# A change to a kernel

A Trainium2 kernel in Tile. Each change is traced through the code before it is run; then its result is given, and at the end why.

## The inputs

From the reference program:

~~~python
D_MODEL = 1024
BATCH = 1
SEQ = 1024
DEPTH = 2
MEM_LEN = 256
Q_BLOCK = 128
MAX_GROUPS = 8
N_BRANCHES = 4
BRANCH_WIDTH = 256
MLA_HEADS = 4
MLA_NOPE = 64
MLA_ROPE = 32
MLA_V = 64
MLA_Q_RANK = 384
MLA_KV_RANK = 256
ROPE_THETA = 10000.0
SB_HEADS = 4
SB_HEAD_DIM = 64
FOX_HEADS = 4
FOX_HEAD_DIM = 64
MEM_HEADS = 4
MEM_HEAD_DIM = 64
MERGE_RANK = 128
RMS_EPS = 1e-6
LN_EPS = 1e-5
DEEPNORM_ALPHA = (2 * DEPTH) ** 0.25
DEEPNORM_BETA = (8 * DEPTH) ** -0.25
IN_SPLITS = (
    MLA_Q_RANK,
    MLA_KV_RANK,
    MLA_ROPE,
    3 * SB_HEADS * SB_HEAD_DIM,
    3 * FOX_HEADS * FOX_HEAD_DIM,
    FOX_HEADS,
    MEM_HEADS * MEM_HEAD_DIM,
    N_BRANCHES * BRANCH_WIDTH,
    MERGE_RANK,
)
IN_WIDTH = sum(IN_SPLITS)
kernel_name = "hybrid_mla_stickbreak_fox_memory_deepnorm"
_drawn_inputs = setup_inputs
def setup_inputs(seed: int = 0) -> dict:
    key = jax.random.key(seed)
    ks = jax.random.split(key, 16)
    f32 = jnp.float32
    def nrm(k, shape, scale):
        return jax.random.normal(k, shape, f32) * scale
    x = nrm(ks[0], (BATCH, SEQ, D_MODEL), 1.0)
    mem = nrm(ks[1], (BATCH, MEM_LEN, D_MODEL), 1.0)
    offsets = jax.random.randint(ks[2], (BATCH, 1), 0, 4096, dtype=jnp.int32)
    positions = (jnp.arange(SEQ, dtype=jnp.int32)[None, :] + offsets).astype(jnp.int32)
    w_in = nrm(ks[3], (DEPTH, D_MODEL, IN_WIDTH), D_MODEL ** -0.5)
    mla_q_norm = 1.0 + nrm(ks[4], (DEPTH, MLA_Q_RANK), 0.02)
    mla_w_qb = nrm(ks[5], (DEPTH, MLA_Q_RANK, MLA_HEADS * (MLA_NOPE + MLA_ROPE)), MLA_Q_RANK ** -0.5)
    mla_kv_norm = 1.0 + nrm(ks[6], (DEPTH, MLA_KV_RANK), 0.02)
    mla_w_kvb = nrm(ks[7], (DEPTH, MLA_KV_RANK, MLA_HEADS * (MLA_NOPE + MLA_V)), MLA_KV_RANK ** -0.5)
    fox_forget_bias = jax.random.uniform(ks[8], (DEPTH, FOX_HEADS), f32, 1.0, 4.0)
    w_mem_kv = nrm(ks[9], (DEPTH, D_MODEL, 2 * MEM_HEADS * MEM_HEAD_DIM), D_MODEL ** -0.5)
    w_merge_up = nrm(ks[10], (DEPTH, MERGE_RANK, N_BRANCHES * D_MODEL), MERGE_RANK ** -0.5)
    w_branch = nrm(ks[11], (DEPTH, N_BRANCHES, BRANCH_WIDTH, D_MODEL), BRANCH_WIDTH ** -0.5 * DEEPNORM_BETA)
    w_out = nrm(ks[12], (DEPTH, D_MODEL, D_MODEL), D_MODEL ** -0.5 * DEEPNORM_BETA)
    ln_gain = 1.0 + nrm(ks[13], (DEPTH, D_MODEL), 0.02)
    ln_bias = nrm(ks[14], (DEPTH, D_MODEL), 0.02)
    return {"x": x, "mem": mem, "positions": positions, "w_in": w_in,
            "mla_q_norm": mla_q_norm, "mla_w_qb": mla_w_qb,
            "mla_kv_norm": mla_kv_norm, "mla_w_kvb": mla_w_kvb,
            "fox_forget_bias": fox_forget_bias, "w_mem_kv": w_mem_kv,
            "w_merge_up": w_merge_up, "w_branch": w_branch, "w_out": w_out,
            "ln_gain": ln_gain, "ln_bias": ln_bias}
def setup_inputs(seed=0):
    import zlib
    import numpy as np
    out = dict(_drawn_inputs(seed))
    spreads = {}
    factors = {'mem': 7.113,
     'mla_q_norm': 8.0,
     'mla_w_qb': 6.643,
     'mla_kv_norm': 8.0,
     'mla_w_kvb': 5.13,
     'fox_forget_bias': 4.014,
     'w_mem_kv': 6.679}
    for name, (base, spread) in spreads.items():
        noise = np.random.default_rng([zlib.crc32(name.encode()), seed]).standard_normal(out[name].shape)
        drawn = base * np.exp(spread * noise) if base else spread * noise
        out[name] = __import__('jax').numpy.asarray(drawn.astype(out[name].dtype))
    for name, factor in factors.items():
        out[name] = (out[name] * factor).astype(out[name].dtype)
    return out
~~~

## The kernel

This version passes the check below. Parts that the changes do not touch are left out, as marked.

~~~python
from contextlib import ExitStack
import numpy as np
import concourse.bass as bass
import concourse.tile as tile
from concourse import mybir
from concourse._compat import with_exitstack
from concourse.masks import make_identity
F32 = mybir.dt.float32
F32R = mybir.dt.float32r
I32 = mybir.dt.int32
AF = mybir.ActivationFunctionType
ALU = mybir.AluOpType
AX = mybir.AxisListType
PSUM = bass.MemoryType.PSUM
DRAM = bass.MemoryType.DRAM
P = 128
D = 1024
S = 1024
DEPTH = 2
NB = S // P
KT = D // P
MEM = 256
QR, KVR, ROPE = 384, 256, 32
HALF = 512
BIG = float(2.0**100)
ALPHA = float((2 * DEPTH) ** 0.25)
# ... lines 27 to 34 left out
TWO_PI = 2.0 * np.pi
ALL = slice(0, P)
def two_pi_parts():
    parts, rest = [], TWO_PI
    for bits in (8, 9, 10):
        e = int(np.floor(np.log2(rest)))
        q = 2.0 ** (e - bits + 1)
        c = np.floor(rest / q) * q
        parts.append(float(c))
        rest -= c
    parts.append(float(np.float32(rest)))
    return parts
@with_exitstack
def decoder_trunk(ctx: ExitStack, tc: tile.TileContext, x, mem, positions, w_in, mla_q_norm, mla_w_qb,
                  mla_kv_norm, mla_w_kvb, fox_forget_bias, w_mem_kv, w_merge_up, w_branch, w_out,
                  ln_gain, ln_bias, out, dump=None):
    nc = tc.nc
    act, dve, pool, pe = nc.scalar, nc.vector, nc.gpsimd, nc.tensor
    cp = ctx.enter_context(tc.tile_pool(name="cp", bufs=1))
    up = ctx.enter_context(tc.tile_pool(name="up", bufs=64))
    wp = ctx.enter_context(tc.tile_pool(name="wp", bufs=7))
    rp = ctx.enter_context(tc.tile_pool(name="rp", bufs=3))
    hp = ctx.enter_context(tc.tile_pool(name="hp", bufs=4))
    tp = ctx.enter_context(tc.tile_pool(name="tp", bufs=2))
    sp = ctx.enter_context(tc.tile_pool(name="sp", bufs=8))
    psc = ctx.enter_context(tc.tile_pool(name="psc", bufs=2, space=PSUM))
    pst = ctx.enter_context(tc.tile_pool(name="pst", bufs=2, space=PSUM))
    psj = ctx.enter_context(tc.tile_pool(name="psj", bufs=2, space=PSUM))
    dp = ctx.enter_context(tc.tile_pool(name="dp", bufs=1, space=DRAM))
    uid = [0]
    def nm(s):
        uid[0] += 1
        return f"{s}_{uid[0]}"
    def U(s, dt=F32R):
        return up.tile([P, HALF], dt, tag="U", name=nm(s))
    def W(s):
        return wp.tile([P, S], F32, tag="W", name=nm(s))
    def TMP(s="tmp"):
        return tp.tile([P, HALF], F32, tag="tmp", name=nm(s))
    def SM(s, n=1):
        return sp.tile([P, 16], F32, tag="sm", name=nm(s))[:, :n]
    def PJ(s="pj"):
        return psj.tile([P, HALF], F32, tag="pj", name=nm(s))
    def PT(s="pt"):
        return pst.tile([P, HALF], F32, tag="pt", name=nm(s))
    def PS(s="sc"):
        return psc.tile([P, S], F32, tag="sc", name=nm(s))
    def f(ap):
        return ap.bitcast(F32)
    def split_evac(src, h, l, scale=None):
        if scale is None:
            act.copy(h, src)
            dve.tensor_tensor(l, src, f(h), ALU.subtract)
        else:
            act.activation(h, src, AF.Copy, scale=scale)
            dve.scalar_tensor_tensor(l, src, scale, f(h), ALU.mult, ALU.subtract)
    def split_pool(src, h, l):
        pool.tensor_scalar(h, src, 1.0, 1.0, ALU.mult, ALU.mult)
        pool.tensor_tensor(l, src, f(h), ALU.subtract)
    ident = cp.tile([P, P], F32, name="ident")
    make_identity(nc, ident)
    ident_r = cp.tile([P, P], F32R, name="ident_r")
    act.copy(ident_r, ident)
    mask = cp.tile([P, S], F32, name="mask")
    pool.memset(mask, 0.0)
    pool.affine_select(mask[:, S - P:], mask[:, S - P:], [[-1, P]], ALU.is_ge, -BIG, base=0, channel_multiplier=1)
    strict = cp.tile([P, P], F32, name="strict")
    pool.memset(strict, 0.0)
    pool.affine_select(strict, strict, [[-1, P]], ALU.is_gt, -BIG, base=0, channel_multiplier=1)
    strict_r = cp.tile([P, P], F32R, name="strict_r")
    act.copy(strict_r, strict)
    ones = cp.tile([P, P], F32, name="ones")
    pool.memset(ones, 1.0)
    tri = cp.tile([P, P], F32, name="tri")
    pool.affine_select(tri, ones, [[1, P]], ALU.is_ge, 0.0, base=0, channel_multiplier=-1)
    pos_i = cp.tile([P, NB], I32, name="pos_i")
    nc.sync.dma_start(pos_i, positions.rearrange("o (b p) -> p (o b)", p=P), allow_slow_non_contiguous=True)
    pos_f = cp.tile([P, NB], F32, name="pos_f")
    dve.tensor_copy(pos_f, pos_i)
    inv = cp.tile([P, 16], F32, name="inv")
    freqs = (10000.0 ** (-np.arange(0, ROPE, 2, dtype=np.float64) / ROPE)).astype(np.float32)
    for j in range(16):
        pool.memset(inv[:, j:j + 1], float(freqs[j]))
    cosT = cp.tile([P, NB, 16], F32, name="cosT")
    sinT = cp.tile([P, NB, 16], F32, name="sinT")
    ang = wp.tile([P, NB, 16], F32, tag="W", name="ang")
    turns = wp.tile([P, NB, 16], F32, tag="W", name="turns")
# ... lines 122 to 125 left out
    for dst, shift in ((sinT, 0.0), (cosT, 0.25)):
        dve.tensor_scalar(turns, ang, float(1.0 / TWO_PI), shift, ALU.mult, ALU.add)
        dve.tensor_scalar(turns, turns, magic, 1.0, ALU.add, ALU.mult)
        dve.tensor_scalar(turns, turns, -magic, 1.0, ALU.add, ALU.mult)
        prev = ang
        for c in parts:
            dve.scalar_tensor_tensor(dst, turns, -c, prev, ALU.mult, ALU.add)
            prev = dst
        if shift:
            dve.tensor_scalar(dst, dst, float(TWO_PI * shift), 1.0, ALU.add, ALU.mult)
        dve.tensor_scalar(dst, dst, 3.1415925, -3.1415925, ALU.min, ALU.max)
        act.activation(dst, dst, AF.Sin)
    xs = dp.tile([S, D], F32, name="xs")
    ckv_d = dp.tile([S, KVR], F32, name="ckv_d")
    cq_d = dp.tile([QR, S], F32, name="cq_d")
    y_d = dp.tile([2 * KVR, S], F32, name="y_d")
    def rsqrt(dst, m, n):
        t = SM("rs_t", n)
        act.activation(t, m, AF.Ln)
        act.activation(dst, t, AF.Exp, scale=-0.5)
        dve.tensor_tensor(t, dst, dst, ALU.mult)
        dve.tensor_tensor(t, t, m, ALU.mult)
        dve.tensor_scalar(t, t, -0.5, 1.5, ALU.mult, ALU.add)
        dve.tensor_tensor(dst, dst, t, ALU.mult)
    xT = {}
    def transpose_x(half, tiles):
        for k in range(KT):
            ps = PT("xtp")
            for t in range(4):
                pe.transpose(ps[:, t * P:(t + 1) * P], tiles[t](k), ident)
            h, l = U("xTh"), U("xTl")
            split_evac(ps, h, l)
            xT[(k, half)] = (h, l)
    def wload(src, nk, c0, cols, queue=None):
        v = src.rearrange("(k p) c -> p k c", p=P)
        res = []
        per = HALF // cols
        for k0 in range(0, nk, per):
            n = min(per, nk - k0)
            raw = rp.tile([P, HALF], F32, tag="wr", name=nm("wr"))[:, :n * cols].rearrange("p (k c) -> p k c", c=cols)
            nc.sync.dma_start(raw, v[:, k0:k0 + n, c0:c0 + cols])
            wh = hp.tile([P, HALF], F32R, tag="wh", name=nm("wh"))[:, :n * cols].rearrange("p (k c) -> p k c", c=cols)
            wl = hp.tile([P, HALF], F32R, tag="wl", name=nm("wl"))[:, :n * cols].rearrange("p (k c) -> p k c", c=cols)
            split_pool(raw, wh, wl)
            for k in range(n):
                res.append((wh[:, k, :], wl[:, k, :]))
        return res
    def wload_u(src, nk, c0, cols, tag):
        res = []
        for k in range(nk):
            raw = rp.tile([P, HALF], F32, tag="wr", name=nm("wr"))[:, :cols]
            nc.sync.dma_start(raw, src[k * P:(k + 1) * P, c0:c0 + cols])
            wh, wl = U(tag + "h")[:, :cols], U(tag + "l")[:, :cols]
            split_pool(raw, wh, wl)
            res.append((wh, wl))
        return res
    def passes(ps, stat, mov, nk):
        for k in range(nk):
            (ah, al), (bh, bl) = stat[k], mov[k]
            pe.matmul(ps, ah, bh, start=k == 0, stop=False)
            pe.matmul(ps, ah, bl, start=False, stop=False)
            pe.matmul(ps, al, bh, start=False, stop=k == nk - 1)
            yield
    pending = []
    class Stream:
        def __init__(self):
            self.todo = []
            self.ready = []
        def add(self, src, nk, c0, cols=P):
            self.todo.append((src, nk, c0, cols))
        def pull(self):
            if self.todo:
                self.ready.append(wload(*self.todo.pop(0)))
        def get(self):
            if not self.ready:
                self.pull()
            r = self.ready.pop(0)
            self.pull()
            return r
    st = Stream()
    def xmov(half):
        return [xT[(k, half)] for k in range(KT)]
    def proj(evac):
        w = st.get()
        for half in range(2):
            ps = PJ()
            yield from passes(ps, w, xmov(half), KT)
            evac(ps, half)
    def stack_pair(dst, scale, order="hl"):
        def evac(ps, half):
            a, b = U("opA"), U("opB")
            for t, r0 in ((a, 0), (b, 64)):
                lo = 64 - r0
                act.activation(t[r0:r0 + 64, :], ps[r0:r0 + 64, :], AF.Copy, scale=scale)
                dve.scalar_tensor_tensor(t[lo:lo + 64, :], ps[r0:r0 + 64, :], scale, f(t[r0:r0 + 64, :]),
                                         ALU.mult, ALU.subtract)
            dst[0].append(a)
            dst[1].append(b)
        return evac
    def v_from_T(vT, nblk):
# ... lines 226 to 237 left out
        return v
    def stream_qkv(base, pair):
        for i in range(3):
            st.add(w_in_l[0], KT, base + 256 * i + pair * P)
    def pair_qkv(op, scale):
        op["q"], op["k"] = ([], []), ([], [])
        yield from proj(stack_pair(op["q"], scale))
        yield from proj(stack_pair(op["k"], 1.0))
        vT = [None, None]
        def evac(ps, half):
            vT[half] = U("vT", F32)
            act.copy(vT[half], ps)
        yield from proj(evac)
        op["v"] = v_from_T(vT, NB)
        yield
    def swapped(q, head, qg):
        s2 = tp.tile([P, 256], F32R, tag="s2", name=nm("s2"), bufs=3)
        src = q[head][qg // 2][:, (qg % 2) * 256:(qg % 2) * 256 + 256]
        nc.sync.dma_start(f(s2[0:64, :]), f(src[64:128, :]))
        nc.sync.dma_start(f(s2[64:128, :]), f(src[0:64, :]))
        return s2
    class Unit:
        def __init__(self, op, head, qg, kind, aux=None):
            self.op, self.head, self.qg, self.kind, self.aux = op, head, qg, kind, aux
            self.p = []
        def prep(self):
            self.s2 = swapped(self.op["q"], self.head, self.qg)
        def qk(self, ps, off, i, keys, w):
            op, h, qg = self.op, self.head, self.qg
            c = (qg % 2) * 256 + i * P
            s1 = op["q"][h][qg // 2][:, c:c + P]
            s2 = self.s2[:, i * P:(i + 1) * P]
            sbm = self.kind == "sb"
            for c0 in range(0, w, HALF):
                n = min(HALF, w - c0)
                o = ps[:, off + c0:off + c0 + n]
                kk = keys(c0 // HALF)[:, :n]
                last = c0 + n == w
                pe.matmul(o, s1, kk, start=True, stop=False)
                fin = self.kind != "mla" and not (sbm and last)
                pe.matmul(o, s2, kk, start=False, stop=fin)
                if self.kind == "mla":
                    pe.matmul(o, op["qpe"][h][qg // 2][:, c:c + P], op["kpe"][c0 // HALF][:, :n], start=False, stop=True)
                if sbm and last:
                    pe.matmul(ps[:, off + w - P:off + w], ident_r, strict_r, start=False, stop=True)
        def scores(self):
            op, h = self.op, self.head
            if self.kind == "mem":
                ps = PS()
                for i in range(2):
                    self.qk(ps, i * MEM, i, lambda c: op["k"][h], MEM)
                    yield
                v3 = ps[:, :HALF].rearrange("p (i k) -> p i k", i=2)
                mx = SM("mx", 2)
                dve.tensor_reduce(mx, v3, AX.X, ALU.max, negate=True)
                p = W("p")
                sm = SM("sm", 2)
                for i in range(2):
                    act.activation(p[:, i * MEM:(i + 1) * MEM], ps[:, i * MEM:(i + 1) * MEM], AF.Exp,
                                   bias=mx[:, i:i + 1], accum_out=sm[:, i:i + 1])
                dve.reciprocal(sm, sm)
                for i in range(2):
                    pool.tensor_scalar(p[:, i * MEM:(i + 1) * MEM], p[:, i * MEM:(i + 1) * MEM], sm[:, i:i + 1], 1.0,
                                       ALU.mult, ALU.mult)
                    self.p.append(p[:, i * MEM:(i + 1) * MEM])
                return
            for i in range(2):
                qb = 2 * self.qg + i
                w = (qb + 1) * P
                ps = PS()
                self.qk(ps, 0, i, lambda c: op["k"][h][c], w)
                yield
                if self.kind == "sb":
                    rt, nt, lt = W("rt"), W("nt"), W("lt")
                    rt, nt, lt = rt[:, :w], nt[:, :w], lt[:, :w]
                    act.activation(nt, ps[:, :w], AF.Abs, scale=0.5)
                    dve.tensor_scalar(rt, ps[:, :w], 0.0, 1.0, ALU.max, ALU.mult)
                    act.activation(lt, nt, AF.Exp, scale=-2.0)
                    act.activation(lt, lt, AF.Ln, bias=1.0)
                    pool.tensor_tensor(nt, rt, nt, ALU.subtract)
                    dve.tensor_tensor_scan(lt[:, ::-1], rt[:, ::-1], lt[:, ::-1], 0.0, ALU.add, ALU.add)
                    dve.scalar_tensor_tensor(nt, nt, 2.0, lt, ALU.mult, ALU.subtract)
                    act.activation(nt, nt, AF.Exp)
                    self.p.append(nt)
                    continue
                p = W("p")[:, :w]
                if self.kind == "fox":
                    ckb, c_nat, hg = self.aux()
                    pool.tensor_scalar(p, ckb[:, :w], -1.0, c_nat[:, qb, hg:hg + 1], ALU.mult, ALU.add)
                    pool.affine_select(p[:, w - P:], p[:, w - P:], [[-1, P]], ALU.is_ge, -BIG, base=0, channel_multiplier=1)
                    bias = p
                else:
                    bias = mask[:, S - w:]
                mx, sm = SM("mx"), SM("sm")
                dve.tensor_tensor_reduce(out=p, in0=ps[:, :w], in1=bias, scale=-1.0, scalar=3.0e38, op0=ALU.add,
                                         op1=ALU.min, accum_out=mx)
                act.activation(p, p, AF.Exp, bias=mx, scale=-1.0, accum_out=sm)
                dve.reciprocal(sm, sm)
                pool.tensor_scalar(p, p, sm, 1.0, ALU.mult, ALU.mult)
                self.p.append(p)
        def chunks(self):
            if self.kind == "mem":
                return [[(0, 0, 0), (1, 1, 0)]]
            g = self.qg
            return [[(2 * j, 0, 0), (2 * j + 1, 1, 0)] for j in range(g)] + [[(2 * g, 1, 0), (2 * g + 1, 0, 1)]]
        def values(self):
            chs = self.chunks()
            y = PJ("y")[:, :256]
            held = []
            def av(j):
                ph, pl = held[j]
                seq = [(b, s, q0, ph) for b, s, q0 in chs[j]] + [(b, s, q0, pl) for b, s, q0 in reversed(chs[j])]
                for n, (b, s, q0, src) in enumerate(seq):
                    pe.matmul(y[:, q0 * P:256], self.op["v"][b][:, self.head, :], src[:, s * 256 + q0 * P:s * 256 + 256],
                              start=j == 0 and n == 0, stop=j == len(chs) - 1 and n == len(seq) - 1)
            for j, ch in enumerate(chs):
                pt = PT()
                lo = HALF
                for b, s, q0 in ch:
                    for i in range(q0, 2):
                        c = s * 256 + i * P
                        lo = min(lo, c)
                        pe.transpose(pt[:, c:c + P], self.p[i][:, b * P:(b + 1) * P], ident)
                ph = tp.tile([P, HALF], F32R, tag="ph", name=nm("ph"))
                pl = tp.tile([P, HALF], F32R, tag="pl", name=nm("pl"))
                split_evac(pt[:, lo:], ph[:, lo:], pl[:, lo:])
                held.append((ph, pl))
                yield
                if j:
                    av(j - 1)
                    yield
            av(len(chs) - 1)
            yt = self.op["y"][self.qg // 2]
            c = (self.qg % 2) * 256
            r0 = 64 * self.head
            t = TMP("yc")
            act.copy(t[r0:r0 + 64, :256], y[64 - r0:128 - r0, :])
            dve.tensor_tensor(yt[r0:r0 + 64, c:c + 256], y[r0:r0 + 64, :], t[r0:r0 + 64, :256], ALU.add)
            yield
    def chain(*gens):
        for g in gens:
            yield from g
    def drain(g):
        for _ in g:
            pass
    def steps(g, n):
        for _ in range(n):
            if next(g, 0) == 0:
                return
    def run(units, filler, total):
        order = []
        for u in units:
            order.append(u)
        gaps = sum(len(u.chunks()) * 2 + 2 for u in units)
        done = [0, 0]
        def gap():
            done[0] += 1
            want = done[0] * total // gaps
            steps(filler, want - done[1])
            done[1] = want
        for u in order[:2]:
            u.prep()
        prev = None
        for i, u in enumerate(order + [None]):
            if u is not None:
                if i + 2 < len(order):
                    order[i + 2].prep()
                for _ in u.scores():
                    gap()
            if prev is not None:
                for _ in prev.values():
                    gap()
            prev = u
        drain(filler)
    w_in_l = [None]
    def x_tiles(src, half):
        tiles = []
        for t in range(4):
            hs = []
            r = (half * 4 + t) * P
            xt = W("xn")
            nc.sync.dma_start(xt, src[r:r + P, :])
            tiles.append(lambda k, xt=xt: xt[:, k * P:(k + 1) * P])
        return tiles
    for half in range(2):
        transpose_x(half, x_tiles(x[0], half))
    for layer in range(DEPTH):
        w_in_l[0] = w_in[layer]
        last_layer = layer == DEPTH - 1
        xsrc = x[0] if layer == 0 else xs
        nc.scalar.preload_act_table_set("natural_log_exp_and_others")
        wA = []
        for k in range(KT):
            raw = rp.tile([P, HALF], F32, tag="wr", name=nm("wr"))[:, :292]
            nc.sync.dma_start(raw[:, :288], w_in[layer, k * P:(k + 1) * P, QR:QR + 288])
            nc.sync.dma_start(raw[:, 288:292], w_in[layer, k * P:(k + 1) * P, FF0:FF0 + 4])
            wh, wl = U("wAh")[:, :292], U("wAl")[:, :292]
            split_pool(raw, wh, wl)
            wA.append((wh, wl))
        stream_qkv(FOX0, 0)
        st.pull()
        ckv = [U("ckv", F32).rearrange("p (b c) -> p b c", b=2) for _ in range(4)]
        kpn = tp.tile([P, NB, ROPE], F32, tag="kpn", name=nm("kpn"), bufs=1)
        fn = tp.tile([P, NB, 4], F32, tag="fn", name=nm("fn"), bufs=1)
        ssk = SM("ssk", NB)
        for b in range(NB):
            ps = PJ("pA")
            toks = [tuple(t[:, (b % 4) * P:(b % 4) * P + P] for t in xT[(k, b // 4)]) for k in range(KT)]
            drain(passes(ps[:, :292], toks, wA, KT))
# ... lines 447 to 449 left out
            junk = TMP("junk")
            dve.tensor_tensor_reduce(out=junk[:, :256], in0=ckv[b // 2][:, b % 2, :], in1=ckv[b // 2][:, b % 2, :], scale=1.0,
                                     scalar=0.0, op0=ALU.mult, op1=ALU.add, accum_out=ssk[:, b:b + 1])
        del wA
        fb = tp.tile([P, 4], F32, tag="fb", name=nm("fb"), bufs=1)
        nc.sync.dma_start(fb, fox_forget_bias[layer].partition_broadcast(P))
        for h in range(4):
            dve.tensor_scalar(fn[:, :, h], fn[:, :, h], fb[:, h:h + 1], 1.0, ALU.add, ALU.mult)
        lf = tp.tile([P, NB, 4], F32, tag="lf", name=nm("lf"), bufs=1)
        act.activation(lf, fn, AF.Abs)
        act.activation(lf, lf, AF.Exp, scale=-1.0)
        act.activation(lf, lf, AF.Ln, bias=1.0)
        dve.tensor_scalar(fn, fn, 0.0, 1.0, ALU.min, ALU.mult)
        dve.tensor_tensor(lf, fn, lf, ALU.subtract)
        ps = PT("cum")
        lff = lf.rearrange("p b h -> p (b h)")
        pe.matmul(ps[:, 0:32], tri, lff, start=True, stop=True)
        pe.matmul(ps[:, 64:96], ones, lff, start=True, stop=True)
        c_nat = tp.tile([P, NB, 4], F32, tag="cn", name=nm("cn"), bufs=1)
        pre = tp.tile([P, NB, 4], F32, tag="pre", name=nm("pre"), bufs=1)
        tot = ps[:, 64:96].rearrange("p (b h) -> p b h", h=4)
        dve.memset(pre[:, 0, :], 0.0)
        for b in range(1, NB):
            dve.tensor_tensor(pre[:, b, :], tot[:, b - 1, :], pre[:, b - 1, :], ALU.add)
        dve.tensor_tensor(c_nat, ps[:, 0:32].rearrange("p (b h) -> p b h", h=4), pre, ALU.add)
        rk = SM("rk", NB)
        dve.tensor_scalar(ssk, ssk, 1.0 / KVR, 1e-6, ALU.mult, ALU.add)
        rsqrt(rk, ssk, NB)
        for b in range(NB):
            pool.tensor_scalar(ckv[b // 2][:, b % 2, :], ckv[b // 2][:, b % 2, :], rk[:, b:b + 1], 1.0, ALU.mult, ALU.mult)
            if b % 2:
                nc.sync.dma_start(ckv_d[(b - 1) * P:(b + 1) * P, :].rearrange("(b p) c -> p b c", p=P), ckv[b // 2])
        del ckv
        rot = tp.tile([P, NB, ROPE], F32, tag="rot", name=nm("rot"), bufs=1)
        rt2 = tp.tile([P, NB, 16], F32, tag="rt2", name=nm("rt2"), bufs=1)
        def rope(dst, src, cs, sn, t, mul):
            x1, x2 = src[..., 0:16], src[..., 16:32]
            mul(dst[..., 0:16], x1, cs, ALU.mult)
            mul(t, x2, sn, ALU.mult)
            mul(dst[..., 0:16], dst[..., 0:16], t, ALU.subtract)
            mul(dst[..., 16:32], x1, sn, ALU.mult)
            mul(t, x2, cs, ALU.mult)
            mul(dst[..., 16:32], dst[..., 16:32], t, ALU.add)
        rope(rot, kpn, cosT, sinT, rt2, pool.tensor_tensor)
        def ckb_for(hg):
            ps = PS("ckp")
            for b in range(NB):
                pe.transpose(ps[:, b * P:(b + 1) * P], c_nat[:, b, hg:hg + 1].broadcast_to((P, P)), ident)
            t = W("ckb")
            act.copy(t, ps)
            return t
        def fox_units(op, pair):
            us = []
            for h in range(2):
                cell = []
                def aux(h=h, cell=cell):
                    if not cell:
                        cell.append(ckb_for(2 * pair + h))
                    return cell[0], c_nat, 2 * pair + h
                us += [Unit(op, h, g, "fox", aux) for g in range(4)]
            return us
        def new_op():
            return {"y": [U("y", F32), U("y", F32)]}
        def units(op, kind):
            return [Unit(op, h, g, kind) for h in range(2) for g in range(4)]
        ys = {}
        fox = [{}, {}]
        sb = [{}, {}]
        mr = [None, None]
        def evac_mr(ps, half):
            mr[half] = U("mr", F32)
            act.copy(mr[half], ps)
        gq = tp.tile([P, 3], F32, tag="gq", name=nm("gq"), bufs=1)
        gk = tp.tile([P, 2], F32, tag="gk", name=nm("gk"), bufs=1)
        nc.sync.dma_start(gq, mla_q_norm[layer].rearrange("(k p) -> p k", p=P), allow_slow_non_contiguous=True)
        nc.sync.dma_start(gk, mla_kv_norm[layer].rearrange("(k p) -> p k", p=P), allow_slow_non_contiguous=True)
        def cq_all():
            cq = [[None, None] for _ in range(3)]
            sq = [None, None]
            for i in range(3):
                def evac(ps, half):
                    t = U("cq", F32)
                    act.copy(t, ps)
                    cq[i][half] = t
                    if i == 0:
                        sq[half] = U("sq", F32)
                        pool.tensor_tensor(sq[half], t, t, ALU.mult)
                    else:
                        q2 = TMP("q2")
                        pool.tensor_tensor(q2, t, t, ALU.mult)
                        pool.tensor_tensor(sq[half], sq[half], q2, ALU.add)
                yield from proj(evac)
            ss = SM("ssq", NB)
            ps = PT("ssp")
            for b in range(NB):
                pe.matmul(ps[:, 2 * b:2 * b + 1], sq[b // 4][:, (b % 4) * P:(b % 4) * P + P], ones[:, 0:1], start=True, stop=True)
            dve.tensor_scalar(ss, ps[:, 0:16].rearrange("p (b t) -> p b t", t=2)[:, :, 0], 1.0 / QR, 1e-6, ALU.mult, ALU.add)
            yield
            rq = SM("rq", NB)
            rsqrt(rq, ss, NB)
            yield
            for half in range(2):
                ps = PT("rqb")
                for b in range(4):
                    c = 4 * half + b
                    pe.transpose(ps[:, b * P:(b + 1) * P], rq[:, c:c + 1].broadcast_to((P, P)), ident)
                for i in range(3):
                    t = cq[i][half]
                    dve.scalar_tensor_tensor(t, t, gq[:, i:i + 1], ps, ALU.mult, ALU.mult)
                    nc.sync.dma_start(cq_d[i * P:(i + 1) * P, half * HALF:(half + 1) * HALF], t)
                yield
        mo = [{}, {}]
        def mem_prep():
            m2 = []
            for b in range(2):
                t = W("memn")
                nc.sync.dma_start(t, mem[0, b * P:(b + 1) * P, :])
                m2.append(t)
            memT = []
            for k0 in range(0, KT, 2):
                ps = PT("mtp")
                for k in range(2):
                    for b in range(2):
                        pe.transpose(ps[:, k * 256 + b * P:k * 256 + (b + 1) * P], m2[b][:, (k0 + k) * P:(k0 + k + 1) * P], ident)
                h, l = U("memh"), U("meml")
                split_evac(ps, h, l)
                for k in range(2):
                    memT.append((h[:, k * 256:(k + 1) * 256], l[:, k * 256:(k + 1) * 256]))
                yield
            for pair in range(2):
                w = st.get()
                ps = PJ("mk")
                yield from passes(ps[:, :MEM], w, memT, KT)
                a = U("mk")
                ks = (a[:, 0:MEM], a[:, MEM:])
                for t, r0 in zip(ks, (0, 64)):
                    lo = 64 - r0
                    act.copy(t[r0:r0 + 64, :], ps[r0:r0 + 64, :MEM])
                    dve.tensor_tensor(t[lo:lo + 64, :], ps[r0:r0 + 64, :MEM], f(t[r0:r0 + 64, :]), ALU.subtract)
                mo[pair]["k"] = ks
                w = st.get()
                ps = PJ("mv")
                yield from passes(ps[:, :MEM], w, memT, KT)
                t = TMP("mvT")
                act.copy(t[:, :MEM], ps[:, :MEM])
                mo[pair]["v"] = v_from_T([t], 2)
                yield
        gt = {}
        def gate(n, pair):
            def evac(ps, half):
                t = U("gate", F32)
                act.activation(t, ps, AF.Tanh, scale=0.5)
                dve.scalar_tensor_tensor(t, t, 1.0, ps, ALU.add, ALU.mult)
                if (n, pair) in ys:
                    y = ys[(n, pair)][half]
                    pool.tensor_tensor(y, y, t, ALU.mult)
                    if n != 2:
                        r = (0 if n == 1 else KVR) + pair * P
                        nc.sync.dma_start(y_d[r:r + P, half * HALF:(half + 1) * HALF], y)
                        ys[(n, pair)][half] = None
                else:
                    gt[(n, pair, half)] = t
            yield from proj(evac)
        drain(pair_qkv(fox[0], SC64))
        stream_qkv(FOX0, 1)
        stream_qkv(SB0, 0)
        fox[0].update(new_op())
        ys[(2, 0)] = fox[0]["y"]
        run(fox_units(fox[0], 0), pair_qkv(fox[1], SC64), 49)
        fox[0].clear()
        fox[1].update(new_op())
        ys[(2, 1)] = fox[1]["y"]
        stream_qkv(SB0, 1)
        run(fox_units(fox[1], 1), pair_qkv(sb[0], SC64), 49)
        fox[1].clear()
        sb[0].update(new_op())
        ys[(1, 0)] = sb[0]["y"]
# ... lines 627 to 630 left out
        run(units(sb[0], "sb"), pair_qkv(sb[1], SC64), 49)
        sb[0].clear()
        sb[1].update(new_op())
        ys[(1, 1)] = sb[1]["y"]
        for i in range(3):
            st.add(w_in_l[0], KT, i * P)
        for pair in range(2):
            st.add(w_mem_kv[layer], KT, pair * P)
            st.add(w_mem_kv[layer], KT, 256 + pair * P)
        run(units(sb[1], "sb"), chain(proj(stack_pair(mo[0]["q"], SC64)), proj(stack_pair(mo[1]["q"], SC64)), proj(evac_mr)), 48)
        sb[1].clear()
        for n, pair in ((2, 0), (2, 1), (1, 0), (1, 1), (3, 0), (3, 1), (0, 0), (0, 1)):
            st.add(w_in_l[0], KT, GZ0 + n * 256 + pair * P)
        drain(chain(cq_all(), mem_prep()))
        nc.scalar.preload_act_table_set("exp_and_others")
        for pair in range(2):
            mo[pair].update(new_op())
        run(units(mo[0], "mem") + units(mo[1], "mem"), chain(gate(2, 0), gate(2, 1), gate(1, 0), gate(1, 1)), 64)
        for pair in range(2):
            ys[(3, pair)] = mo[pair]["y"]
            mo[pair].clear()
        drain(chain(gate(3, 0), gate(3, 1), gate(0, 0), gate(0, 1)))
        xT.clear()
        wkv_h, wkv_l = [], []
        for k in range(2):
            raw = rp.tile([P, HALF], F32, tag="wr", name=nm("wr"))
# ... lines 657 to 660 left out
            split_pool(sv, hv, lv)
            wkv_h.append(h)
            wkv_l.append(l)
        ckvT = {}
        for half in range(2):
# ... lines 666 to 680 left out
        def wsl(h, l, n, c0):
            return [(h[k][:, c0:c0 + P], l[k][:, c0:c0 + P]) for k in range(n)]
        def mla_k(pair):
            for half in range(2):
                ps = PJ()
                yield from passes(ps, wsl(wkv_h, wkv_l, 2, pair * P), [ckvT[(k, half)] for k in range(2)], 2)
                stack_pair(ml[pair]["k"], 1.0)(ps, half)
        def mla_v(pair):
            vT = []
            for half in range(2):
                ps = PJ()
                yield from passes(ps, wsl(wkv_h, wkv_l, 2, 256 + pair * P), [ckvT[(k, half)] for k in range(2)], 2)
                t = U("vT", F32)
                act.copy(t, ps)
                vT.append(t)
            ml[pair]["v"] = v_from_T(vT, NB)
            yield
        t4 = wp.tile([P, NB, 4, ROPE], F32R, tag="W", name=nm("t4"))
# ... lines 699 to 710 left out
        def mla_q(half):
# ... lines 712 to 733 left out
            for b2 in range(2):
                t4 = wp.tile([P, 2, 4, 4, ROPE], F32R, tag="W", name=nm("qt4"))
                for b in range(2):
# ... lines 737 to 739 left out
                    dve.tensor_tensor(t[:, :, 1::2, :], qb_, f(t[:, :, 0::2, :]), ALU.subtract)
                    t4s.append(t)
            yield
            for h in range(4):
# ... lines 744 to 747 left out
                act.copy(o, pt)
                qpe[h].append(o)
            yield
        drain(chain(mla_k(0), mla_v(0), mla_k(1), mla_v(1)))
        del ckvT, wkv_h, wkv_l, t4
        wq_h, wq_l = [], []
        for k in range(3):
            raw = rp.tile([P, HALF], F32, tag="wr", name=nm("wr"))
# ... lines 756 to 758 left out
            for c0, c1, d0 in ((0, 64, 0), (64, 96, 256)):
                n = 4 * (c1 - c0)
                hv, lv = (t[:, d0:d0 + n].rearrange("p (h c) -> p h c", h=4) for t in (h, l))
                split_pool(sv[:, :, c0:c1], hv, lv)
            wq_h.append(h)
            wq_l.append(l)
        drain(chain(mla_q(0), mla_q(1)))
        del wq_h, wq_l
# ... lines 767 to 771 left out
        def split_y(n):
            for pair in range(2):
                for half in range(2):
                    y = ys[(n, pair)][half]
                    if y is None:
                        y = U("y", F32)
                        r = (0 if n == 1 else KVR) + pair * P
                        nc.sync.dma_start(y, y_d[r:r + P, half * HALF:(half + 1) * HALF])
                    h, l = U("ybh"), U("ybl")
                    split_evac(y, h, l, 0.25)
                    yb[(n, pair, half)] = (h, l)
                del ys[(n, pair)]
        acc = {}
        merged = {}
        def stream_merge(n):
            for ct in range(KT):
                st.add(w_merge_up[layer], 1, n * D + ct * P)
                st.add(w_branch[layer, n], 2, ct * P)
        def merge(n, first, final):
            if first:
                for half in range(2):
                    h, l = U("mrh"), U("mrl")
                    split_evac(mr[half], h, l)
                    mr[half] = (h, l)
            split_y(n)
            for ct in range(KT):
                wu = st.get()
                wb = st.get()
                for half in range(2):
                    pg = PJ("pg")
                    drain(passes(pg, wu, [mr[half]], 1))
                    t = TMP("mg")
                    act.activation(t, pg, AF.Tanh, scale=0.5)
                    yield
                    pb = PJ("pb")
                    drain(passes(pb, wb, [yb[(n, pr, half)] for pr in range(2)], 2))
                    if first:
                        acc[(ct, half)] = U("acc", F32)
                        dve.scalar_tensor_tensor(acc[(ct, half)], t, 1.0, pb, ALU.add, ALU.mult)
                    else:
                        a = acc[(ct, half)]
                        dve.scalar_tensor_tensor(t, t, 1.0, pb, ALU.add, ALU.mult)
                        pool.tensor_tensor(a, a, t, ALU.add)
                        if final:
                            h, l = U("mgh"), U("mgl")
                            split_evac(a, h, l)
                            merged[(ct, half)] = (h, l)
                            del acc[(ct, half)]
                    yield
            for pr in range(2):
                for half in range(2):
                    del yb[(n, pr, half)]
# ... lines 824 to 827 left out
        mg = chain(merge(2, True, False), merge(1, False, False), merge(3, False, False))
        run(units(ml[0], "mla") + units(ml[1], "mla"), mg, 96)
        stream_merge(0)
        for pair in range(2):
            for half in range(2):
                y = ml[pair]["y"][half]
                pool.tensor_tensor(y, y, gt[(0, pair, half)], ALU.mult)
            ys[(0, pair)] = ml[pair]["y"]
            ml[pair].clear()
        gt.clear()
        drain(merge(0, False, True))
        del mr
        nc.scalar.preload_act_table_set("natural_log_exp_and_others")
        gb = []
        for src in (ln_gain, ln_bias):
            t = W("lnp")
            nc.sync.dma_start(t, src[layer].partition_broadcast(P))
            gb.append(t)
        stats = tp.tile([P, NB, 2, 6], F32, tag="bst", name=nm("bst"), bufs=1)
        res = {}
        nat = {}
        def ln(t):
# ... lines 850 to 856 left out
            for half in range(2):
                c = slice(half * HALF, half * HALF + HALF)
                dve.tensor_scalar(o[:, c], res[(t, half)], mv[:, 0:1], r, ALU.subtract, ALU.mult)
                del res[(t, half)]
            pool.tensor_tensor(o, o, gb[0], ALU.mult)
            dve.tensor_tensor(o, o, gb[1], ALU.add)
            dst = out[0] if last_layer else xs
            nc.sync.dma_start(dst[t * P:(t + 1) * P, :], o)
            nat[t] = o
        for col in range(2):
            wo = wload_u(w_out[layer], KT, col * HALF, HALF, "wo")
            for t in range(NB):
                xr = U("xr", F32)
                nc.sync.dma_start(xr, xsrc[t * P:(t + 1) * P, col * HALF:(col + 1) * HALF])
                ps = PJ("po")
                toks = [tuple(m[:, (t % 4) * P:(t % 4) * P + P] for m in merged[(k, t // 4)]) for k in range(KT)]
                drain(passes(ps, toks, wo, KT))
# ... lines 874 to 877 left out
                if col:
                    ln(t)
                    if t == 4 and not last_layer:
                        transpose_x(0, [lambda k, o=nat[i]: o[:, k * P:(k + 1) * P] for i in range(4)])
                        for i in range(4):
                            del nat[i]
            del wo
        if not last_layer:
            transpose_x(1, [lambda k, o=nat[i]: o[:, k * P:(k + 1) * P] for i in range(4, 8)])
        nat.clear()
        merged.clear()
_INS = ("x", "mem", "positions", "w_in", "mla_q_norm", "mla_w_qb", "mla_kv_norm", "mla_w_kvb", "fox_forget_bias",
        "w_mem_kv", "w_merge_up", "w_branch", "w_out", "ln_gain", "ln_bias")
def kernel(**inputs):
    import concourse.bacc as bacc
    from concourse.bass_utils import run_bass_kernel_spmd
    nc = bacc.Bacc("TRN2", target_bir_lowering=False, num_devices=1)
    arrays, args = {}, []
    for name in _INS:
        a = np.ascontiguousarray(inputs[name])
        arrays[f"in_{name}_dram"] = a
        args.append(nc.dram_tensor(f"in_{name}_dram", a.shape, mybir.dt.from_np(a.dtype), kind="ExternalInput").ap())
    args.append(nc.dram_tensor("out_0_dram", (1, S, D), F32, kind="ExternalOutput").ap())
    with tile.TileContext(nc) as tc:
        decoder_trunk(tc, *args)
    r = run_bass_kernel_spmd(nc, [arrays], core_ids=[0])
    return r.results[0]["out_0_dram"]
~~~

## The check

Each version is built for the chip and then run in the instruction-level simulator with its race detector on. The run must end, and the outputs must be finite and agree with the reference within bounds. A version can fail by a data race, a semaphore race, a deadlock, NaN or inf, wrong values, a read of memory that it has not written, or a refusal by the build. The simulator fills memory that was never written with NaN and refuses most reads of bytes that still belong to an earlier tile. Tile gives a tile its slot at its first write; tiles of one tag take their slots in the order in which the code first writes them, while other ready work may be reordered; a deadlock over slots is found when the kernel is built. The race detector takes semaphore waits and drains, with what follows from them, as order. Queue order serves between TensorE's matmuls and transposes, except in the row-tile case below; on another engine it does not order a compute instruction's write after an earlier compute instruction's read, whatever the distance. It also counts as data races, when nothing orders them, two engines on one PSUM bank and 32-partition quadrant, reads included; two matmuls from different row tiles of one tiling mode into one bank and quadrant; and two Pool instructions in which different Q7 cores both read or both write the same 16 partitions, the cores being counted from each operand's start partition. A wait on an engine's compute instruction covers its earlier compute instructions. Most reads of SBUF or PSUM bytes last written under another tensor's name are refused, padding included.

## Change 1, to the kernel above

~~~diff
--- before.py
+++ after.py
@@ -57,9 +57,10 @@
     hp = ctx.enter_context(tc.tile_pool(name="hp", bufs=4))
     tp = ctx.enter_context(tc.tile_pool(name="tp", bufs=2))
     sp = ctx.enter_context(tc.tile_pool(name="sp", bufs=8))
-    psc = ctx.enter_context(tc.tile_pool(name="psc", bufs=2, space=PSUM))
+    psc = ctx.enter_context(tc.tile_pool(name="psc", bufs=1, space=PSUM))
     pst = ctx.enter_context(tc.tile_pool(name="pst", bufs=2, space=PSUM))
-    psj = ctx.enter_context(tc.tile_pool(name="psj", bufs=2, space=PSUM))
+    psj = ctx.enter_context(tc.tile_pool(name="psj", bufs=3, space=PSUM))
+    psy = ctx.enter_context(tc.tile_pool(name="psy", bufs=1, space=PSUM))
     dp = ctx.enter_context(tc.tile_pool(name="dp", bufs=1, space=DRAM))
     uid = [0]
     def nm(s):
@@ -81,6 +82,22 @@
         return psc.tile([P, S], F32, tag="sc", name=nm(s))
     def f(ap):
         return ap.bitcast(F32)
+    table_load = [None]
+    table_users = []
+    def after(later, earlier):
+        tc.add_manual_dep(later.ins, earlier.ins.name,
+                          mybir.DependencyInfo(mybir.DependencyClass.NoSync, mybir.DependencyReason.DATA), reason="table")
+    def tfn(*args, **kw):
+        i = act.activation(*args, **kw)
+        if table_load[0] is not None:
+            after(i, table_load[0])
+        table_users.append(i)
+    def table(name):
+        i = act.preload_act_table_set(name)
+        for u in table_users:
+            after(i, u)
+        table_users.clear()
+        table_load[0] = i
     def split_evac(src, h, l, scale=None):
         if scale is None:
             act.copy(h, src)
@@ -134,15 +151,15 @@
         if shift:
             dve.tensor_scalar(dst, dst, float(TWO_PI * shift), 1.0, ALU.add, ALU.mult)
         dve.tensor_scalar(dst, dst, 3.1415925, -3.1415925, ALU.min, ALU.max)
-        act.activation(dst, dst, AF.Sin)
+        tfn(dst, dst, AF.Sin)
     xs = dp.tile([S, D], F32, name="xs")
     ckv_d = dp.tile([S, KVR], F32, name="ckv_d")
     cq_d = dp.tile([QR, S], F32, name="cq_d")
     y_d = dp.tile([2 * KVR, S], F32, name="y_d")
     def rsqrt(dst, m, n):
         t = SM("rs_t", n)
-        act.activation(t, m, AF.Ln)
-        act.activation(dst, t, AF.Exp, scale=-0.5)
+        tfn(t, m, AF.Ln)
+        tfn(dst, t, AF.Exp, scale=-0.5)
         dve.tensor_tensor(t, dst, dst, ALU.mult)
         dve.tensor_tensor(t, t, m, ALU.mult)
         dve.tensor_scalar(t, t, -0.5, 1.5, ALU.mult, ALU.add)
@@ -293,7 +310,7 @@
                 p = W("p")
                 sm = SM("sm", 2)
                 for i in range(2):
-                    act.activation(p[:, i * MEM:(i + 1) * MEM], ps[:, i * MEM:(i + 1) * MEM], AF.Exp,
+                    tfn(p[:, i * MEM:(i + 1) * MEM], ps[:, i * MEM:(i + 1) * MEM], AF.Exp,
                                    bias=mx[:, i:i + 1], accum_out=sm[:, i:i + 1])
                 dve.reciprocal(sm, sm)
                 for i in range(2):
@@ -304,6 +321,11 @@
             for i in range(2):
                 qb = 2 * self.qg + i
                 w = (qb + 1) * P
+                if self.kind == "fox":
+                    ckb, c_nat, hg = self.aux()
+                    p = W("p")[:, :w]
+                    pool.tensor_scalar(p, ckb[:, :w], -1.0, c_nat[:, qb, hg:hg + 1], ALU.mult, ALU.add)
+                    pool.affine_select(p[:, w - P:], p[:, w - P:], [[-1, P]], ALU.is_ge, -BIG, base=0, channel_multiplier=1)
                 ps = PS()
                 self.qk(ps, 0, i, lambda c: op["k"][h][c], w)
                 yield
@@ -312,26 +334,21 @@
                     rt, nt, lt = rt[:, :w], nt[:, :w], lt[:, :w]
                     act.activation(nt, ps[:, :w], AF.Abs, scale=0.5)
                     dve.tensor_scalar(rt, ps[:, :w], 0.0, 1.0, ALU.max, ALU.mult)
-                    act.activation(lt, nt, AF.Exp, scale=-2.0)
-                    act.activation(lt, lt, AF.Ln, bias=1.0)
+                    tfn(lt, nt, AF.Exp, scale=-2.0)
+                    tfn(lt, lt, AF.Ln, bias=1.0)
                     pool.tensor_tensor(nt, rt, nt, ALU.subtract)
                     dve.tensor_tensor_scan(lt[:, ::-1], rt[:, ::-1], lt[:, ::-1], 0.0, ALU.add, ALU.add)
                     dve.scalar_tensor_tensor(nt, nt, 2.0, lt, ALU.mult, ALU.subtract)
-                    act.activation(nt, nt, AF.Exp)
+                    tfn(nt, nt, AF.Exp)
                     self.p.append(nt)
                     continue
-                p = W("p")[:, :w]
-                if self.kind == "fox":
-                    ckb, c_nat, hg = self.aux()
-                    pool.tensor_scalar(p, ckb[:, :w], -1.0, c_nat[:, qb, hg:hg + 1], ALU.mult, ALU.add)
-                    pool.affine_select(p[:, w - P:], p[:, w - P:], [[-1, P]], ALU.is_ge, -BIG, base=0, channel_multiplier=1)
-                    bias = p
-                else:
-                    bias = mask[:, S - w:]
+                if self.kind == "mla":
+                    p = W("p")[:, :w]
+                bias = p if self.kind == "fox" else mask[:, S - w:]
                 mx, sm = SM("mx"), SM("sm")
                 dve.tensor_tensor_reduce(out=p, in0=ps[:, :w], in1=bias, scale=-1.0, scalar=3.0e38, op0=ALU.add,
                                          op1=ALU.min, accum_out=mx)
-                act.activation(p, p, AF.Exp, bias=mx, scale=-1.0, accum_out=sm)
+                tfn(p, p, AF.Exp, bias=mx, scale=-1.0, accum_out=sm)
                 dve.reciprocal(sm, sm)
                 pool.tensor_scalar(p, p, sm, 1.0, ALU.mult, ALU.mult)
                 self.p.append(p)
@@ -342,7 +359,7 @@
             return [[(2 * j, 0, 0), (2 * j + 1, 1, 0)] for j in range(g)] + [[(2 * g, 1, 0), (2 * g + 1, 0, 1)]]
         def values(self):
             chs = self.chunks()
-            y = PJ("y")[:, :256]
+            y = psy.tile([P, HALF], F32, tag="y", name=nm("y"))[:, :256]
             held = []
             def av(j):
                 ph, pl = held[j]
@@ -425,7 +442,7 @@
         w_in_l[0] = w_in[layer]
         last_layer = layer == DEPTH - 1
         xsrc = x[0] if layer == 0 else xs
-        nc.scalar.preload_act_table_set("natural_log_exp_and_others")
+        table("natural_log_exp_and_others")
         wA = []
         for k in range(KT):
             raw = rp.tile([P, HALF], F32, tag="wr", name=nm("wr"))[:, :292]
@@ -457,8 +474,8 @@
             dve.tensor_scalar(fn[:, :, h], fn[:, :, h], fb[:, h:h + 1], 1.0, ALU.add, ALU.mult)
         lf = tp.tile([P, NB, 4], F32, tag="lf", name=nm("lf"), bufs=1)
         act.activation(lf, fn, AF.Abs)
-        act.activation(lf, lf, AF.Exp, scale=-1.0)
-        act.activation(lf, lf, AF.Ln, bias=1.0)
+        tfn(lf, lf, AF.Exp, scale=-1.0)
+        tfn(lf, lf, AF.Ln, bias=1.0)
         dve.tensor_scalar(fn, fn, 0.0, 1.0, ALU.min, ALU.mult)
         dve.tensor_tensor(lf, fn, lf, ALU.subtract)
         ps = PT("cum")
@@ -598,7 +615,7 @@
         def gate(n, pair):
             def evac(ps, half):
                 t = U("gate", F32)
-                act.activation(t, ps, AF.Tanh, scale=0.5)
+                tfn(t, ps, AF.Tanh, scale=0.5)
                 dve.scalar_tensor_tensor(t, t, 1.0, ps, ALU.add, ALU.mult)
                 if (n, pair) in ys:
                     y = ys[(n, pair)][half]
@@ -642,7 +659,7 @@
         for n, pair in ((2, 0), (2, 1), (1, 0), (1, 1), (3, 0), (3, 1), (0, 0), (0, 1)):
             st.add(w_in_l[0], KT, GZ0 + n * 256 + pair * P)
         drain(chain(cq_all(), mem_prep()))
-        nc.scalar.preload_act_table_set("exp_and_others")
+        table("exp_and_others")
         for pair in range(2):
             mo[pair].update(new_op())
         run(units(mo[0], "mem") + units(mo[1], "mem"), chain(gate(2, 0), gate(2, 1), gate(1, 0), gate(1, 1)), 64)
@@ -801,7 +818,7 @@
                     pg = PJ("pg")
                     drain(passes(pg, wu, [mr[half]], 1))
                     t = TMP("mg")
-                    act.activation(t, pg, AF.Tanh, scale=0.5)
+                    tfn(t, pg, AF.Tanh, scale=0.5)
                     yield
                     pb = PJ("pb")
                     drain(passes(pb, wb, [yb[(n, pr, half)] for pr in range(2)], 2))
@@ -837,7 +854,7 @@
         gt.clear()
         drain(merge(0, False, True))
         del mr
-        nc.scalar.preload_act_table_set("natural_log_exp_and_others")
+        table("natural_log_exp_and_others")
         gb = []
         for src in (ln_gain, ln_bias):
             t = W("lnp")
~~~

### Trace

1. The hunks in order:
   - Pools: `psc` goes from 2 to 1 buffer, `psj` from 2 to 3, and a new `psy` has 1.
   - New helpers `after`, `tfn` and `table` add NoSync edges on ScalarE.
   - Sin, and the Ln and Exp of `rsqrt`, go through `tfn`.
   - So does the Exp of the mem units.
   - The fox units call `self.aux()`, take `p` and write their bias before `PS()`.
   - The sb, mla and fox activations go through `tfn`, and `p` and `bias` are chosen by kind.
   - `y` in `values` moves from tag `pj` to `psy`.
   - The three preloads become `table(...)`, and the Exp and Ln of `lf` and the Tanh of gate and merge become `tfn`.

2. PSUM space. A `sc` tile is `[P, S]` F32, 4 KiB per partition, two banks. `pt`, `pj` and `y` are 512 F32, one bank each. After the change the banks are 2 + 2 + 3 + 1 = 8. Before, they were 4 + 2 + 2 = 8. The Trainium skill's PSUM page gives 8 banks of 2 KiB, so the pools fill PSUM exactly and the build has room.

3. Can the single `sc` slot deadlock in fox? In the old order, `ps = PS()` and its `qk` came first, and then `self.aux()` called `ckb_for`, whose `ps = PS("ckp")` is the same tag. With one slot, `ckp` would wait for the release of `ps`. That release needs `dve.tensor_tensor_reduce(out=p, in0=ps[:, :w], in1=bias...)`, which needs `ckb`: a cycle. The new code calls `ckb, c_nat, hg = self.aux()` above `ps = PS()`.
   - Head 0, unit 0, block 0: `ckp` takes the slot and eight transposes write it. `act.copy(t, ps)` is its last read. Then the score tile takes the slot.
   - Block 1: `cell` is full, so there is no `ckp`. The slot is freed by block 0's reduce, which the code writes earlier.
   - Unit 4 (head 1, qg 0): a new `ckp`, after unit 3's last reduce.
   At no point in code order are two `sc` tiles live here, so the moved call closes it.

4. The other users of `sc`. For sb, `ps` is last read by the Abs and by `dve.tensor_scalar(rt, ps[:, :w], ...)`, both before block 1's `PS()`. For mem, one `ps` per unit is read by the max reduce and two Exps, and the unit ends. For mla, one reduce reads it. In each case the next tile's first matmul waits on reads written earlier.

5. Does filler inside the `yield` of `scores` take `sc` while a score tile is open? `pair_qkv` uses `PJ` through `proj`, then `v_from_T`, whose body is left out, so which PSUM tag it takes is not seen. `gate` uses `PJ`, and `merge` uses `PJ` for `pg` and `pb`. The printed fillers take no `PS`. `mla_q` and lines 666 to 680 are partly out of view too, but they are drained while no unit is open.

6. Slots of tag `W` (7) under the earlier fox writes. First-write order is ckb, p00, p01, p10, p11, then values(u0) is issued, then p20, p21: seven tiles. p30 takes the slot of p00, whose transposes were issued in values(u0), before scores(u2). At unit 4, the new `ckb` comes after values(u2). Live then are p30, p31 and perhaps the old `ckb`, whose last read is unit 3's `pool.tensor_scalar`. The new `ckb` makes four, and the two new `p` tiles make six. Moving the `p` write ahead of `qk` does not change the order inside the tag, because `ckb` is still written before the first `p`. The fillers of these runs write no `W` in the printed lines. sb peaks at two old `nt`, one current `nt` and three new tiles: six.

7. `y` in `psy`. `values` is a generator that is run to its end before the next unit's values start. The first write is the first matmul of `av(0)`, and the last read is `dve.tensor_tensor(yt[...], y[r0:r0 + 64, :], ...)`. The next `y` is written afterwards, so one slot serves. For qg 0, `chs` is `[[(0,1,0),(1,0,1)]]`, whose first matmul has `start` true and covers columns 0 to 256. A later `stop` ends the group. With `y` alone in its bank, no other group's `first_mm` can clear its bits. The copy on ScalarE, the add on VectorE and the matmuls share one tile, so Tile's bank tracking orders them.

8. `PJ` now serves only projections and `mem_prep`. Taking `y` out lowers pressure: `merge` has `pg`, released by its Tanh, and `pb`, released by the scalar_tensor_tensor. Three slots suffice.

9. Are names defined on every path? `p` in fox is set before the yield in the same trip. In mla, `if self.kind == "mla": p = W("p")[:, :w]`. sb leaves by `continue`, and mem has returned. `bias` follows the kind. In fox the reduce reads `p` fully written: `pool.tensor_scalar(p, ckb[:, :w], ...)` writes all `w` columns, then affine_select rewrites the last 128. `c_nat[:, qb, hg:hg + 1]` was written before any unit. No unwritten byte is read.

10. The manual edges. `after(i, table_load[0])` runs from a later activation to the earlier load, and `after(i, u)` from the load to earlier users. All pairs are on ScalarE, and the arguments match `add_manual_dep(from_inst, to_inst.name, ...)`. Does any edge point backwards in code? The Sin users come before any load, so `table_load[0]` is None and they are only targets of the first `table`. At the second `table`, all listed users are already traced; then `table_users.clear()`. Layer 1 repeats this. Every edge goes back to an already traced instruction, so with steps 3 to 8 code order remains a valid schedule and no cycle forms. The NoSync class adds no semaphore wait. It replaces no data edge either, since the load touches no tile.

11. Are the functions right for the loaded set? Ln and Exp run under `natural_log_exp_and_others`. Tanh and Exp run after `exp_and_others`, which the Trainium skill's ScalarE page lists as holding both. The third load precedes the `ln` code, whose body is partly left out. Copy and Abs stay on `act`; that page calls copy and abs filler present in every set, so leaving them without edges does not alter a result. Whether `preload_act_table_set` returns an object with `.ins` is not visible in the old code, which discards it; a small build risk remains.

12. Arithmetic is unchanged: operands, scales and accumulation order are the same. The fox bias only moves earlier, and its Pool operands are SBUF tiles.

13. Weighing: no fault was followed to an end. The riskiest new access is `ckp` sharing the only `sc` slot with the score tile, and it is closed by `ckb, c_nat, hg = self.aux()` standing above `ps = PS()`. What remains is the unseen `v_from_T` taking a `PS` tile inside a gap, and the return value of the preload. The forecast is that the version passes.

Verdict before the run: it passes the check (chance of passing: 83 in 100).

### Result

The version passed the check.

## Why change 1 passed

A near version deadlocked:

~~~text
DeadlockException: Deadlock detected!
Tile gq_2402_9966 (needed by I-9968, InstDMACopy from kernel.py::541) is waiting for a slot of tag 'gq' of pool 'tp' (bufs=1); all of that tag's slots are held by gq_119_700.
Tile gk_2403_9967 (needed by I-9969, InstDMACopy from kernel.py::542) is waiting for a slot of tag 'gk' of pool 'tp' (bufs=1); all of that tag's slots are held by gk_120_701.
Tile s2_183_1006 (needed by I-1007, InstDMACopy from kernel.py::273) is waiting for a slot of tag 's2' of pool 'tp' (bufs=3); all of that tag's slots are held by s2_157_930, s2_158_933, s2_159_936.
[cut]
~~~

From that version to this one:

~~~diff
--- before.py
+++ after.py
@@ -322,4 +322,9 @@
                 qb = 2 * self.qg + i
                 w = (qb + 1) * P
+                if self.kind == "fox":
+                    ckb, c_nat, hg = self.aux()
+                    p = W("p")[:, :w]
+                    pool.tensor_scalar(p, ckb[:, :w], -1.0, c_nat[:, qb, hg:hg + 1], ALU.mult, ALU.add)
+                    pool.affine_select(p[:, w - P:], p[:, w - P:], [[-1, P]], ALU.is_ge, -BIG, base=0, channel_multiplier=1)
                 ps = PS()
                 self.qk(ps, 0, i, lambda c: op["k"][h][c], w)
@@ -338,12 +343,7 @@
                     self.p.append(nt)
                     continue
-                p = W("p")[:, :w]
-                if self.kind == "fox":
-                    ckb, c_nat, hg = self.aux()
-                    pool.tensor_scalar(p, ckb[:, :w], -1.0, c_nat[:, qb, hg:hg + 1], ALU.mult, ALU.add)
-                    pool.affine_select(p[:, w - P:], p[:, w - P:], [[-1, P]], ALU.is_ge, -BIG, base=0, channel_multiplier=1)
-                    bias = p
-                else:
-                    bias = mask[:, S - w:]
+                if self.kind == "mla":
+                    p = W("p")[:, :w]
+                bias = p if self.kind == "fox" else mask[:, S - w:]
                 mx, sm = SM("mx"), SM("sm")
                 dve.tensor_tensor_reduce(out=p, in0=ps[:, :w], in1=bias, scale=-1.0, scalar=3.0e38, op0=ALU.add,
~~~

The change leaves tag `sc` one slot (`psc` has `bufs=1`), and two writers share it: the score tile from `ps = PS()` and `ckp`, the tile from `ps = PS("ckp")` in `ckb_for`. They must never be live together.

For a head's first fox block, `aux` has an empty `cell` and calls `ckb_for`. The new code runs `ckb, c_nat, hg = self.aux()` above `ps = PS()`. So `ckp` is written and copied out by `act.copy(t, ps)` before the score tile needs the slot.

The near version called `aux` after `qk` and the yield. The score tile then held the slot until `tensor_tensor_reduce`, whose `in1` is `p`. That `p` needs `ckb`, which needs `ckp`, which waits for the same slot. This cycle follows from the code: two tiles, one slot, and tiles of a tag first written in code order.

The printed part of the message names `gq`, `gk` and `s2`, not `sc`; it is cut. Those waits are likely consequences: the score matmuls read `s2`, so the stalled units keep its three slots, and later tiles queue behind. The lines that differ move `aux`, with the fox writes of `p`, above `PS`. The kernel before the change has the old order too; there `psc` with `bufs=2` gave both tiles a slot.

On a chip. No chip run of this version is shown, and a pass in the simulator leaves that open.

The trace in hindsight. Step 3 decided it and reached the real cause: it gives the cycle of the old order, and the near run's deadlock fits it.

Step 1 is too broad in "The sb, mla and fox activations go through `tfn`": the Abs of sb stays on `act`, as step 11 says.

Step 8 is false in "`PJ` now serves only projections and `mem_prep`": `PJ("pA")`, `PJ("po")`, and `pg` and `pb` in `merge` use that tag too, the last two named later in the same step. Its outcome stands.

Step 5 rested partly on left-out lines: the body of `v_from_T` and the drained code around `mla_q`. Step 11 left open what `preload_act_table_set` returns. The result settles both doubts for the build: the run ended, so no unseen `sc` tile blocked it, and `.ins` exists.

To carry over. When a change cuts a PSUM pool to one buffer, list every writer of that tag, including those reached through a lazy helper, and check that each tile's last read needs nothing that first needs a later-written tile of the tag.
